# Closing layer norm: a third of the row tiles finished on ScalarE and GpSimd instead of VectorE, with a reordered output store

A Trainium2 kernel in raw Bass, reviewed for correctness before it was run.

## The reference

~~~python
import jax, jax.numpy as jnp
from jax import lax
import numpy as np
D_MODEL = 1024
BATCH = 1
SEQ = 2048
DEPTH = 1
DEC_BATCH = 8
DEC_SEQ = 1
PAST_LEN = 16384
PAGE_SIZE = 128
N_HEADS = 8
N_KV_HEADS = 2
HEAD_DIM = 64
Q_GROUP = N_HEADS // N_KV_HEADS
ATTN_DIM = N_HEADS * HEAD_DIM
KV_DIM = N_KV_HEADS * HEAD_DIM
WINDOW = 128
ATTN_BLOCK = WINDOW
ROPE_THETA = 10000.0
ATTN_SCALE = HEAD_DIM ** -0.5
CONV_CH = D_MODEL - ATTN_DIM
CONV_WIDTH = 31
MIX_DIM = ATTN_DIM + CONV_CH
IN_DIM = ATTN_DIM + 2 * KV_DIM + 2 * CONV_CH
N_GROUPS = 4
EXPERTS_PER_GROUP = 8
N_EXPERTS = N_GROUPS * EXPERTS_PER_GROUP
TOP_K_IN_GROUP = 2
D_FF_EXPERT = 256
DISPATCH_BLOCK = 128
LN_EPS = 1e-5
NEG_INF = -1e30
ALPHA = (2.0 * DEPTH) ** 0.25
BETA = (8.0 * DEPTH) ** -0.25
kernel_name = "hymba_swa_sink_conformer_hiermoe_step"
def layer_norm(x, g, b):
    xf = x.astype(jnp.float32)
    mu = jnp.mean(xf, axis=-1, keepdims=True)
    var = jnp.mean(jnp.square(xf - mu), axis=-1, keepdims=True)
    y = (xf - mu) * lax.rsqrt(var + LN_EPS) * g.astype(jnp.float32) + b.astype(jnp.float32)
    return y.astype(x.dtype)
def rope(x, pos):
    half = HEAD_DIM // 2
    inv = ROPE_THETA ** (-jnp.arange(half, dtype=jnp.float32) / half)
    ang = pos.astype(jnp.float32)[:, None] * inv
    cos = jnp.cos(ang)[:, None, :]
    sin = jnp.sin(ang)[:, None, :]
    x1 = x[..., :half].astype(jnp.float32)
    x2 = x[..., half:].astype(jnp.float32)
    return jnp.concatenate([x1 * cos - x2 * sin, x2 * cos + x1 * sin], axis=-1).astype(x.dtype)
def window_mask(qpos, kpos):
    d = qpos[..., :, None] - kpos[..., None, :]
    return (d >= 0) & (d < WINDOW) & (kpos[..., None, :] >= 0)
def attend(q, k, v, mask, sinks):
    s = jnp.einsum('...qkgd,...skd->...kgqs', q, k).astype(jnp.float32) * ATTN_SCALE
    s = jnp.where(mask, s, NEG_INF)
    sink = jnp.broadcast_to(sinks.astype(jnp.float32).reshape(N_KV_HEADS, Q_GROUP, 1, 1), s.shape[:-1] + (1,))
    p = jax.nn.softmax(jnp.concatenate([s, sink], axis=-1), axis=-1)[..., :-1]
    return jnp.einsum('...kgqs,...skd->...qkgd', p.astype(v.dtype), v)
def banded_window_attention(q, k, v, sinks):
    b, t = q.shape[0], q.shape[1]
    nblk = t // ATTN_BLOCK
    qb = q.reshape(b, nblk, ATTN_BLOCK, N_KV_HEADS, Q_GROUP, HEAD_DIM)
    def band(z):
        zp = jnp.pad(z, ((0, 0), (ATTN_BLOCK, 0), (0, 0), (0, 0)))
        zp = zp.reshape(b, nblk + 1, ATTN_BLOCK, N_KV_HEADS, HEAD_DIM)
        return jnp.concatenate([zp[:, :-1], zp[:, 1:]], axis=2)
    qpos = jnp.arange(t).reshape(nblk, ATTN_BLOCK)
    kp_all = jnp.arange(-ATTN_BLOCK, t).reshape(nblk + 1, ATTN_BLOCK)
    kpos = jnp.concatenate([kp_all[:-1], kp_all[1:]], axis=-1)
    mask = window_mask(qpos, kpos)
    out = attend(qb, band(k), band(v), mask[:, None, None], sinks)
    return out.reshape(b, t, ATTN_DIM)
def cached_window_attention(q, keys, vals, pos, sinks):
    b, t = q.shape[0], q.shape[1]
    kpos = pos[0] - WINDOW + jnp.arange(WINDOW + t)
    mask = window_mask(pos, kpos)
    out = attend(q, keys, vals, mask[None, None, None], sinks)
    return out.reshape(b, t, ATTN_DIM)
def depthwise_causal_conv(u_ext, w, bias):
    y = lax.conv_general_dilated(u_ext, w[:, None, :].astype(u_ext.dtype), window_strides=(1,),
                                 padding='VALID', dimension_numbers=('NWC', 'WIO', 'NWC'),
                                 feature_group_count=CONV_CH)
    return y + bias
def hier_moe(x2d, w_rg, w_re, w1, w3, w2):
    n = x2d.shape[0]
    lg = jnp.einsum('nd,dg->ng', x2d, w_rg).astype(jnp.float32)
    p_group = jax.nn.softmax(lg, axis=-1)
    g_idx = jnp.argmax(lg, axis=-1)
    p_g = jnp.take_along_axis(p_group, g_idx[:, None], axis=-1)[:, 0]
    le = jnp.einsum('nd,dge->nge', x2d, w_re).astype(jnp.float32)
    le_sel = jnp.take_along_axis(le, g_idx[:, None, None], axis=1)[:, 0]
    top_v, top_i = lax.top_k(le_sel, TOP_K_IN_GROUP)
    gate = p_g[:, None] * jax.nn.softmax(top_v, axis=-1)
    expert = g_idx[:, None] * EXPERTS_PER_GROUP + top_i
    nk = n * TOP_K_IN_GROUP
    e_flat = expert.reshape(-1)
    tok = jnp.arange(nk) // TOP_K_IN_GROUP
    counts = jnp.zeros((N_EXPERTS,), jnp.int32).at[e_flat].add(1)
    padded = (counts + DISPATCH_BLOCK - 1) // DISPATCH_BLOCK * DISPATCH_BLOCK
    pad_end = jnp.cumsum(padded)
    pad_start = pad_end - padded
    start = jnp.cumsum(counts) - counts
    order = jnp.argsort(e_flat, stable=True)
    e_sorted = e_flat[order]
    dest_sorted = pad_start[e_sorted] + (jnp.arange(nk) - start[e_sorted])
    dest = jnp.zeros((nk,), jnp.int32).at[order].set(dest_sorted.astype(jnp.int32))
    n_blocks = (nk + DISPATCH_BLOCK - 1) // DISPATCH_BLOCK + N_EXPERTS
    xbuf = jnp.zeros((n_blocks * DISPATCH_BLOCK, x2d.shape[1]), x2d.dtype).at[dest].set(x2d[tok])
    block_expert = jnp.clip(jnp.searchsorted(pad_end, jnp.arange(n_blocks) * DISPATCH_BLOCK, side='right'),
                            0, N_EXPERTS - 1)
    def run_block(args):
        xb, e = args
        h = jax.nn.silu(xb @ w1[e]) * (xb @ w3[e])
        return h @ w2[e]
    ybuf = lax.map(run_block, (xbuf.reshape(n_blocks, DISPATCH_BLOCK, -1), block_expert))
    y = ybuf.reshape(n_blocks * DISPATCH_BLOCK, -1)[dest].reshape(n, TOP_K_IN_GROUP, -1)
    return jnp.einsum('nk,nkd->nd', gate.astype(x2d.dtype), y)
def decoder_layer(x, pos, prev_k, prev_v, conv_prefix, w_in, b_in, sinks, conv_w, conv_b,
                  ln_conv_g, ln_conv_b, w_out, b_out, ln1_g, ln1_b, w_rg, w_re, w1, w3, w2,
                  ln2_g, ln2_b):
    nb, t, _ = x.shape
    proj = jnp.einsum('btd,de->bte', x, w_in) + b_in
    q, k, v, ca, cg = jnp.split(proj, [ATTN_DIM, ATTN_DIM + KV_DIM, ATTN_DIM + 2 * KV_DIM,
                                       ATTN_DIM + 2 * KV_DIM + CONV_CH], axis=-1)
    q = rope(q.reshape(nb, t, N_HEADS, HEAD_DIM), pos).reshape(nb, t, N_KV_HEADS, Q_GROUP, HEAD_DIM)
    k = rope(k.reshape(nb, t, N_KV_HEADS, HEAD_DIM), pos)
    v = v.reshape(nb, t, N_KV_HEADS, HEAD_DIM)
    if prev_k is None:
        attn = banded_window_attention(q, k, v, sinks)
        keys, vals = k, v
    else:
        keys = jnp.concatenate([prev_k, k], axis=1)
        vals = jnp.concatenate([prev_v, v], axis=1)
        attn = cached_window_attention(q, keys, vals, pos, sinks)
    new_k = keys[:, -WINDOW:]
    new_v = vals[:, -WINDOW:]
    u = ca * jax.nn.sigmoid(cg)
    u_ext = jnp.concatenate([conv_prefix, u], axis=1)
    conv = jax.nn.silu(layer_norm(depthwise_causal_conv(u_ext, conv_w, conv_b), ln_conv_g, ln_conv_b))
    new_conv = u_ext[:, -(CONV_WIDTH - 1):]
    mix = jnp.einsum('bte,ed->btd', jnp.concatenate([attn, conv], axis=-1), w_out) + b_out
    h = layer_norm(ALPHA * x + mix, ln1_g, ln1_b)
    f = hier_moe(h.reshape(nb * t, D_MODEL), w_rg, w_re, w1, w3, w2).reshape(nb, t, D_MODEL)
    y = layer_norm(ALPHA * h + f, ln2_g, ln2_b)
    return y, new_k, new_v, new_conv
def setup_inputs(seed: int = 0) -> dict:
    key = jax.random.key(seed)
    ks = jax.random.split(key, 24)
    def nrm(k, shape, scale):
        return jax.random.normal(k, shape, jnp.float32) * scale
    col_scale = jnp.ones((IN_DIM,), jnp.float32).at[ATTN_DIM + KV_DIM:ATTN_DIM + 2 * KV_DIM].set(BETA)
    return {
        "x_prompt": nrm(ks[0], (BATCH, SEQ, D_MODEL), 1.0),
        "x_sample": nrm(ks[1], (DEC_BATCH, DEC_SEQ, D_MODEL), 1.0),
        "cache_k": nrm(ks[2], (DEPTH, DEC_BATCH, WINDOW, N_KV_HEADS, HEAD_DIM), 1.0),
        "cache_v": nrm(ks[3], (DEPTH, DEC_BATCH, WINDOW, N_KV_HEADS, HEAD_DIM), 0.5),
        "state_conv": nrm(ks[4], (DEPTH, DEC_BATCH, CONV_WIDTH - 1, CONV_CH), 0.5),
        "w_in": nrm(ks[5], (DEPTH, D_MODEL, IN_DIM), D_MODEL ** -0.5) * col_scale,
        "b_in": nrm(ks[6], (DEPTH, IN_DIM), 0.02),
        "sinks": nrm(ks[7], (DEPTH, N_HEADS), 1.0),
        "conv_w": nrm(ks[8], (DEPTH, CONV_WIDTH, CONV_CH), CONV_WIDTH ** -0.5),
        "conv_b": nrm(ks[9], (DEPTH, CONV_CH), 0.02),
        "ln_conv_g": 1.0 + nrm(ks[10], (DEPTH, CONV_CH), 0.05),
        "ln_conv_b": nrm(ks[11], (DEPTH, CONV_CH), 0.02),
        "w_out": nrm(ks[12], (DEPTH, MIX_DIM, D_MODEL), MIX_DIM ** -0.5) * BETA,
        "b_out": nrm(ks[13], (DEPTH, D_MODEL), 0.02),
        "ln1_g": 1.0 + nrm(ks[14], (DEPTH, D_MODEL), 0.05),
        "ln1_b": nrm(ks[15], (DEPTH, D_MODEL), 0.02),
        "w_router_group": nrm(ks[16], (DEPTH, D_MODEL, N_GROUPS), D_MODEL ** -0.5),
        "w_router_expert": nrm(ks[17], (DEPTH, D_MODEL, N_GROUPS, EXPERTS_PER_GROUP), D_MODEL ** -0.5),
        "w1": nrm(ks[18], (DEPTH, N_EXPERTS, D_MODEL, D_FF_EXPERT), D_MODEL ** -0.5),
        "w3": nrm(ks[19], (DEPTH, N_EXPERTS, D_MODEL, D_FF_EXPERT), D_MODEL ** -0.5),
        "w2": nrm(ks[20], (DEPTH, N_EXPERTS, D_FF_EXPERT, D_MODEL), D_FF_EXPERT ** -0.5) * BETA,
        "ln2_g": 1.0 + nrm(ks[21], (DEPTH, D_MODEL), 0.05),
        "ln2_b": nrm(ks[22], (DEPTH, D_MODEL), 0.02),
    }
def reference(x_prompt, x_sample, cache_k, cache_v, state_conv, w_in, b_in, sinks, conv_w, conv_b,
              ln_conv_g, ln_conv_b, w_out, b_out, ln1_g, ln1_b, w_router_group, w_router_expert,
              w1, w3, w2, ln2_g, ln2_b):
    pos_p = jnp.arange(x_prompt.shape[1])
    pos_s = PAST_LEN + jnp.arange(x_sample.shape[1])
    zero_prefix = jnp.zeros((x_prompt.shape[0], CONV_WIDTH - 1, CONV_CH), x_prompt.dtype)
    yp, ys = x_prompt, x_sample
    kp_l, vp_l, cp_l, ks_l, vs_l, cs_l = [], [], [], [], [], []
    for l in range(DEPTH):
        params = (w_in[l], b_in[l], sinks[l], conv_w[l], conv_b[l], ln_conv_g[l], ln_conv_b[l],
                  w_out[l], b_out[l], ln1_g[l], ln1_b[l], w_router_group[l], w_router_expert[l],
                  w1[l], w3[l], w2[l], ln2_g[l], ln2_b[l])
        yp, kp, vp, cp = decoder_layer(yp, pos_p, None, None, zero_prefix, *params)
        ys, k_s, v_s, c_s = decoder_layer(ys, pos_s, cache_k[l], cache_v[l], state_conv[l], *params)
        kp_l.append(kp); vp_l.append(vp); cp_l.append(cp)
        ks_l.append(k_s); vs_l.append(v_s); cs_l.append(c_s)
    new_k_prompt = jnp.stack(kp_l)
    new_v_prompt = jnp.stack(vp_l)
    new_conv_prompt = jnp.stack(cp_l)
    new_k_sample = jnp.stack(ks_l)
    new_v_sample = jnp.stack(vs_l)
    new_conv_sample = jnp.stack(cs_l)
    return (yp, ys, new_k_prompt, new_v_prompt, new_conv_prompt, new_k_sample, new_v_sample, new_conv_sample)
_drawn_inputs = setup_inputs
def setup_inputs(seed=0):
    import zlib
    import numpy as np
    out = dict(_drawn_inputs(seed))
    spreads = {}
    factors = {'sinks': 59.807,
     'conv_b': 4.322,
     'ln_conv_g': 3.164,
     'ln_conv_b': 7.161,
     'ln2_b': 2.834,
     'b_out': 3.217}
    for name, (base, spread) in spreads.items():
        noise = np.random.default_rng([zlib.crc32(name.encode()), seed]).standard_normal(out[name].shape)
        drawn = base * np.exp(spread * noise) if base else spread * noise
        out[name] = __import__('jax').numpy.asarray(drawn.astype(out[name].dtype))
    for name, factor in factors.items():
        out[name] = (out[name] * factor).astype(out[name].dtype)
    return out
~~~

## The kernel before

This version passed the check below.

Parts that the change does not touch are left out, as marked.

~~~python
from contextlib import ExitStack, nullcontext
import numpy as np
import concourse.bass as bass
from concourse import mybir
F32 = mybir.dt.float32
I32 = mybir.dt.int32
U32 = mybir.dt.uint32
ALU = mybir.AluOpType
ACT = mybir.ActivationFunctionType
AX = mybir.AxisListType.X
P = 128
D = 1024
SEQ = 2048
DEC = 8
HEADS, KVH, HD = 8, 2, 64
G = HEADS // KVH
HALF = HD // 2
AD = HEADS * HD
KVD = KVH * HD
WIN = 128
CH = D - AD
TAPS = 31
IN = AD + 2 * KVD + 2 * CH
NG, EPG = 4, 8
NE = NG * EPG
FF = 256
EPS = 1e-5
ALPHA = 2.0 ** 0.25
SCALE = HD ** -0.5
NEG = -1e30
PAST = 16384
QKV = AD + 2 * KVD
KD = D // P
CC = CH // P
NT = SEQ // P
TOK = SEQ + DEC
PAIRS = 2 * TOK
U = P // 2
NU = (PAIRS + NE * U - 2) // U
NB = -(-NU // 2)
RING = 3
WR = 4
WCOLS = 2 * KD * FF + 2 * D
WINS = SEQ // 32
SPAN = 32 + TAPS - 1
CHUNKS = 16
MAXC = -(-TOK // P)
NBT = 2 * NB
assert NBT <= P
FEWEST = PAIRS // P + 1
UN = 6
CAP = MAXC * P
AW = D + 16
NR = NG + NE + 1
# ... lines 55 to 60 left out
NCONST = _n
# ... lines 62 to 123 left out
    got["wr"] = wr.reshape(P, KD * NR)
    for name in ("conv_w", "conv_b", "ln_conv_g", "ln_conv_b"):
        got.pop(name)
    got["consts"] = constants()
    got["slots"] = empty_slots()
    got["zeros"] = np.zeros((P, AW), np.float32)
    return {f"in_{name}": np.ascontiguousarray(value, dtype=np.float32) for name, value in got.items()}
def after(eng, sem, tile, per=1):
    if isinstance(tile, int) and tile < 0:
        return
    eng.wait_ge(sem, (tile + 1) * per)
SEMS = """const_in params_in wc_in0 wc_in1 wc_in2 wqkv_in w_out_in xt_in0 xt_in1 g_init ln1_in pad_in
pe_x pe_prod pair_sum d_ok a_ok xt_first c_ev sig_ok u_ok u_st ug_in toe_in0 toe_in1
pe_q q_ev kv_ev rope_q rope_k pe_T T_ev pe_scA pe_scB scA_ev scB_ev nmA_ok nmB_ok expA_ok expB_ok pA_ok pB_ok
pe_fA pe_fB ptA_ev ptB_ev pe_vB at_ev at_st pe_cv cv_ev cvd_st0 cvd_st1
cn_in0 cn_in1 am_in0 am_in1 xr_in0 xr_in1 xb_ok cstat_ok cnm_ok z_ev pe_z zl_ok zs_ok mix_ok
pe_o0 pe_o1 o0_ev o1_ev lstat_ok lrs_ok dg_ok lz_ok h_ok h_out0 h_out1 sum_out0 sum_out1 hp_in pe_hT hT_ev pe_ro ro_ev ro_nm ro_e1 ro_d ro_e2
oh_ok pe_rk rk_ev slot_ok sc_out0 sc_out1 last_out s_cache s_row s_vs
pe_smp sA_ev sm_ok s_exp s_p sD_ev s_fin sconv_ok sN_ev
early_out tab_build pe_tab eids_ok idx_ok tab_ok tab_in0 tab_in1 tab_in2 tab_in3 tab_in4 tab_in5
wu0_ok wu1_ok wd_ok pe_mid xg_in0 xg_in1 xg_in2 w0_ld w1_ld w2_ld y_out0 y_out1 pe_up pe_gT pe_dn xgT_ev a_sig g_ok gT_ev y_ev0 y_ev1
ln2_in c_in0 c_in1 c_in2 c_in3 c_in4 c_in5 c_va c_rs c_yv c_out
""".split()
def layer(nc, a, o, scratch):
    with ExitStack() as ctx:
        s = {n: ctx.enter_context(nc.semaphore(n)) for n in SEMS}
        def sb(name, cols, dt=F32, rows=P):
            return ctx.enter_context(nc.sbuf_tensor(name, [rows, cols], dt))
        def view(buf, **dims):
            names = list(dims)
            return buf.rearrange(f"p ({' '.join(names)}) -> p {' '.join(names)}", **dims)
        h_pieces, acc_dram, slots_dram, u_dram, conv_dram, at_dram = scratch
        h_dram = h_pieces.rearrange("(r j) c -> r (j c)", j=4)
        big = sb("big", 32768)
        ug = view(big[:, 0:16384], w=WINS, n=256)
        w_qkv = view(big[:, 16384:16384 + KD * QKV], k=KD, n=QKV)
        toe = [view(big[:, 22528 + 1024 * i:22528 + 1024 * (i + 1)], j=8, h=2, m=64) for i in range(2)]
        w_conv = view(big[:, 24576:32768], k=KD, n=2 * CH)
        conv_sb = view(big[:, 24576:32768], w=WINS, n=P)
        w_out = view(big[:, 0:8192], k=KD, n=D)
        wmem = big[:, 8192:32768]
        assert WR * WCOLS <= 32768 - 8192
        w_up = view(big[:, 0:2 * KD * FF], m=2, k=KD, f=FF).rearrange("p m k f -> p k m f")
        dn_copy = [big[:, 2 * KD * FF + 2 * D * i:2 * KD * FF + 2 * D * (i + 1)] for i in range(2)]
        assert 2 * KD * FF + 4 * D <= 8192
        w_dn = [view(buf, k=2, n=D) for buf in dn_copy]
        out_t = view(big[:, 0:(NT + 1) * AW], t=NT + 1, n=AW)
        const = sb("const", NCONST)
        C = {n: const[:, x:y] for n, (x, y) in _c.items()}
        ident = C["ident"]
        lnx = sb("lnx", 3 * D)
        ln_g, ln_b, bx = (lnx[:, D * i:D * (i + 1)] for i in range(3))
        b_conv, b_qkv = ln_g[:, 0:2 * CH], bx[:, 0:QKV]
        wr = sb("wr", KD * NR)
# ... lines 178 to 203 left out
        V = [take(KVD) for _ in range(3)]
# ... lines 205 to 245 left out
        NROW = DEC * (TAPS - 1) // 2
# ... lines 247 to 261 left out
        bank_T = ctx.enter_context(nc.psum_tensor("bank_T", [P, 1024], F32))
        bank_S = ctx.enter_context(nc.psum_tensor("bank_S", [P, 1024], F32))
        P0 = ctx.enter_context(nc.psum_tensor("P0", [P, 512], F32))
        P1 = ctx.enter_context(nc.psum_tensor("P1", [P, 512], F32))
        M0 = ctx.enter_context(nc.psum_tensor("M0", [P, 512], F32))
        M1 = ctx.enter_context(nc.psum_tensor("M1", [P, 512], F32))
        T8 = view(bank_T[:, :], k=KD, t=P)
        CA, CG = (P0, M0), (P1, M1)
        FOUR = ([b[:, 512 * i:512 * (i + 1)] for b in (bank_S, bank_T) for i in range(2)], [b[:, :] for b in (P0, P1, M0, M1)])
        hsum = [prod7[:, (AW - D) * i:(AW - D) * (i + 1)] for i in range(2)]
        PAIRS_IN = NT // 2 - 1
        PAIR = ((P0[:, :], P1[:, :]), (bank_S[:, 0:512], bank_S[:, 512:]))
        UP = [P0, P1, M1]
# ... lines 275 to 286 left out
        piece_idx = view(sb("piece_idx", 4 * RING, I32)[:, :], j=RING, h=2, i=2)
        tabs = sb("tabs", 6 * NE + 8)
        nblk, cum, le_b, junk0, junk1, junk2 = (tabs[:, NE * i:NE * (i + 1)] for i in range(6))
        bex, base, woff, at_b, at_e = (tabs[:, 6 * NE + i:6 * NE + i + 1] for i in range(5))
        block_q = tabs[:, 6 * NE + 5:6 * NE + 8]
        nblk_i = sb("nblk_i", 1, I32)
        ceil_i = sb("ceil_i", NE, I32)
        whole_i = sb("whole_i", NE, I32)
        cum_i = sb("cum_i", NE, I32)
        block_i = sb("block_i", 3 * NBT + 4 * UN, I32)
        idx = sb("idx", UN, I32)
        tick = sb("tick", 64, rows=1)
        c_mv = view(take(2 * (NT + 1)), t=NT + 1, n=2)
        c_ve = take(NT + 1)
        c_rs = take(NT + 1)
        c_sum = take(NT + 1)
        c_two = take(2)
        c_sq = xgT[0].rearrange("p k t -> p (k t)")
        LANDED = ((0, 1), (1, 2), (2, 4), (4, 7), (7, 12), (12, NT + 1))
        RSTD = tuple((t, min(t + 2, NT)) for t in range(0, NT, 2)) + ((NT, NT + 1),)
        LAG = 3
        def part_of(t, parts):
            return [lo <= t < hi for lo, hi in parts].index(True)
        def landed(eng, t):
            q = part_of(t, LANDED)
            lo, hi = LANDED[q]
            eng.wait_ge(s[f"c_in{q}"], 16 * (hi - lo))
        block = ctx.enter_context(nc.Block())
        CONV_IN = list(range(NT + 1))
        QKV_IN = [NT] + list(range(NT))
        OUT_IN = [NT] + list(range(NT))
        LOADS = CONV_IN + QKV_IN
        STEPS = NT + 3
        OUT = [PAIR[0]] + [PAIR[c % 2 == 0] for c in range(1, NT + 1)]
        BY_PE = (0, NT - 1, NT)
        h_parts = flat_ptB
        CHUNK_OF = [(0, 1), (2, 3)] + [(step + 2,) for step in range(2, CHUNKS - 2)]
        CHUNK_OF += [()] * (STEPS - len(CHUNK_OF))
        def rows_of(tile):
            return DEC if tile == NT else P
        def set_bank(half, i):
            at = (i % KVH) * 4 * P + (i // KVH) * 2 * P
            return (bank_S, bank_T)[half][:, at:at + 2 * P]
        def rows_at(tile, side):
            at = side * HD if tile == NT else 0
            return slice(at, at + rows_of(tile))
        def x_landed(load):
# ... lines 334 to 336 left out
        def xbuf(load):
            return (flat_ptA, flat_ptB)[load - 2] if load in (2, 3) else xT[load % 2]
        def xT_of(load):
            buf = xbuf(load)
# ... lines 341 to 344 left out
        def _(sp):
# ... lines 346 to 379 left out
            def bulk(i):
# ... lines 381 to 385 left out
                if 5 <= i <= 8:
                    rows, at = (h_dram, acc_dram)[i % 2], TOK + (i - 5) // 2 * P
                    sp.dma_start(rows[at:at + P, :], a["zeros"][:, 0:AW if i % 2 else D]).then_inc(s["early_out"], 16)
                if i == 9:
                    for src, dst in (("cache_k", "new_k_sample"), ("cache_v", "new_v_sample")):
# ... lines 391 to 471 left out
            for step in range(STEPS):
# ... lines 473 to 496 left out
                if step == 3:
                    sp.dma_start(ln_g, a["ln1_g"].partition_broadcast(P)).then_inc(s["ln1_in"], 16)
                    sp.wait_ge(s["pe_smp"], 2)
                    sp.dma_start(ln_b, a["ln1_b"].partition_broadcast(P)).then_inc(s["ln1_in"], 16)
                if CHUNKS - 1 in CHUNK_OF[step]:
                    sp.wait_ge(s["cv_ev"], CHUNKS)
                    dst = conv_dram.rearrange("(w i) (c h p) -> c h i w p", i=32, c=2, h=2)
                    for part, (lo, hi) in enumerate(((0, 16), (16, WINS))):
                        for h in range(2):
                            for c in range(2):
                                at = h * 64 + c * 32
                                sp.dma_start(dst[c, h][:, lo:hi, :], conv_sb[at:at + 32, lo:hi, :]).then_inc(s[f"cvd_st{part}"], 16)
                        if part == 0:
                            sp.wait_ge(s["pe_cv"], CHUNKS)
# ... lines 511 to 544 left out
            for c in range(NT - 2, NT + 1):
                store_sum(c)
            sp.dma_start(ln_g, a["ln2_g"].partition_broadcast(P)).then_inc(s["ln2_in"], 16)
            sp.dma_start(ln_b, a["ln2_b"].partition_broadcast(P)).then_inc(s["ln2_in"], 16)
            def list_half(b, h):
                at = sp.value_load(block_i[0:1, bass.ds(2 * b + h + 2 * NBT, 1)], min_val=0, max_val=NE * CAP - U)
# ... lines 551 to 556 left out
            for b in range(1, UN):
                list_half(b, 0)
                if b > 1:
                    list_half(b, 1)
            n_blocks = sp.value_load(nblk_i[0:1, :], min_val=FEWEST, max_val=NB)
            def replace(i, q):
                done = sp.value_load(cum_i[0:1, bass.ds((i - 1) * WR + q, 1)], min_val=1, max_val=NB + 1)
                sp.wait_ge(s["eids_ok"], 1)
                sp.wait_ge(s["pe_up"], done)
                for m in range(2):
                    load_matrix(i, q, m)
                sp.wait_ge(s["pe_dn"], done)
                load_matrix(i, q, 2)
            with sp.Fori(1, NE // WR) as i:
                for q in range(WR):
                    replace(i, q)
            sp.wait_ge(s["y_out0"], 16 * ((n_blocks + 1) // 2))
            sp.wait_ge(s["y_out1"], 16 * (n_blocks // 2))
            for t in range(NT + 1):
                n = rows_of(t)
                sp.dma_start(out_t[0:n, t], acc_dram[t * P:t * P + n, :]).then_inc(s[f"c_in{part_of(t, LANDED)}"], 16)
            for t in range(NT + 1):
                n = rows_of(t)
                after(sp, s["c_yv"], t)
                dst = o["y_sample"] if n == DEC else o["y_prompt"][t * P:(t + 1) * P, :]
                sp.dma_start(dst, out_t[0:n, t, 0:D]).then_inc(s["c_out"], 16)
            for sem, v in (("last_out", 3), ("early_out", 9), ("s_row", 3), ("c_out", NT + 1), ("h_out0", NT + 2),
                           ("h_out1", NT)):
                sp.wait_ge(s[sem], 16 * v)
        @block.tensor
        def _(pe):
            mm, tr = nc.tensor.matmul, nc.tensor.transpose
            def conv_in(i):
                lhs, n = xT_of(i), rows_of(CONV_IN[i])
                pe.wait_ge(*x_landed(i))
                after(pe, s["c_ev"], i - 2)
                for k in range(KD):
                    if i == 0 and k in (0, 2, 6):
                        pe.wait_ge(s[f"wc_in{(0, 2, 6).index(k)}"], 16)
                    mm(CA[i % 2][0:n, :], lhs[:, k, :], w_conv[:, k, 0:CH], start=(k == 0), stop=(k == KD - 1))
                    last = mm(CG[i % 2][rows_at(CONV_IN[i], 1), :], lhs[:, k, :], w_conv[:, k, CH:], start=(k == 0), stop=(k == KD - 1))
                last.then_inc(s["pe_x"], 1)
            def sample_in():
                lhs, n = xT_of(NT), DEC
                pe.wait_ge(*x_landed(NT))
# ... lines 602 to 604 left out
                for k in range(KD):
                    low, kk = k < half, k % half
                    mm(CA[0][0:n, :], lhs[:, k, :], (B11 if low else B21)[:, kk, :], start=(k == 0), stop=(k == KD - 1))
                    last = mm(CG[0][rows_at(NT, 1), :], (x_neg if low else x_sum)[:, kk, :], (T3 if low else B22)[:, kk, :],
                              start=(k == 0), stop=(k == KD - 1))
                last.then_inc(s["pe_x"], 1)
# ... lines 611 to 747 left out
            SAMPLE_DONE = {9: ("zl_ok", 1), 2: ("sA_ev", 2), 3: ("s_exp", 1), 4: ("sD_ev", 1), 5: ("s_fin", 1), 6: ("sN_ev", 1)}
# ... lines 749 to 801 left out
            for step in range(STEPS):
                t = step - 2
                I, S, VB = step <= NT, 0 <= t < NT, 0 <= t - 1 < NT
# ... lines 805 to 965 left out
        def _(act):
# ... lines 967 to 975 left out
            for i, tile in enumerate(CONV_IN):
                n = rows_of(tile)
                if tile < NT and i >= 2 and i % 2 == 0:
                    act.wait_ge(s["pe_prod"], 7 * (i // 2 - 1) + 1)
                    fn(prod1, FOUR[(i // 2 - 1) % 2][0], ACT.Copy).then_inc(s["a_ok"], 1)
                after(act, s["c_ev"], i)
                fn(cgb[i % 2][0:n, :], cgb[i % 2][0:n, :], ACT.Sigmoid).then_inc(s["sig_ok"], 1)
# ... lines 983 to 995 left out
            def sample_piece(step):
                if step == 1:
# ... lines 998 to 1003 left out
                    fn(KsT[:, :, WIN - 1], M0[:, 96:96 + DEC], ACT.Copy)
                    fn(qTs.rearrange("p g b -> p (g b)"), M0[:, 0:32], ACT.Copy).then_inc(s["sA_ev"], 1)
                elif step == 2:
                    act.wait_ge(s["pe_smp"], 2)
# ... lines 1008 to 1015 left out
                elif step == 4:
                    act.wait_ge(s["pe_smp"], 4)
                    fn(PTs, M0[:, 128:192], ACT.Copy).then_inc(s["sD_ev"], 1)
                elif step == 5:
                    act.wait_ge(s["pe_smp"], 5)
                    o_v = M0[:, 256:256 + 64].rearrange("p (b kv g) -> p kv g b", b=DEC, kv=KVH)
                    fn(mix_sT[0:HD, 0:G], o_v[0:HD, 0], ACT.Copy)
                    fn(mix_sT[HD:P, 0:G], o_v[HD:P, 1], ACT.Copy).then_inc(s["s_fin"], 1)
                elif step == 6:
                    act.wait_ge(s["pe_smp"], 6)
                    fn(cn[0][0:DEC, :], M0[0:DEC, :], ACT.Copy).then_inc(s["sN_ev"], 1)
            def normal_conv(c):
                n = rows_of(OUT_IN[c])
                after(act, s["cnm_ok"], c)
                after(act, s["pe_z"], c - 2)
                fn(z[c % 2][0:n, :], cn[c % 2][0:n, :], ACT.Identity, bias=cnm[c % 2][0:n, :],
                   scale=crs[c % 2][0:n, :]).then_inc(s["z_ev"], 1)
            def swish_conv(c):
                n = rows_of(OUT_IN[c])
                after(act, s["zl_ok"], c)
                fn(zsig[:, :, 0:n], zlin[:, :, 0:n], ACT.Sigmoid).then_inc(s["zs_ok"], 1)
            def scale_h(c):
                n = rows_of(OUT_IN[c])
                after(act, s["dg_ok"], c)
                after(act, s["lrs_ok"], c)
                fn(r[c % 2][0:n, :], r[c % 2][0:n, :], ACT.Copy, scale=lrs[0:n, :]).then_inc(s["lz_ok"], 1)
            def gate_exps(c):
                n = rows_of(OUT_IN[c])
                after(act, s["ro_nm"], c)
                fn(eg4[0:n, :], lg8[0:n, 0:NG], ACT.Exp, bias=ngm[0:n, :], scale=1.0, accum_out=gsum[0:n, :]).then_inc(s["ro_e1"], 1)
                after(act, s["ro_d"], c)
                fn(re2[0:n, :], rd[0:n, :], ACT.Exp).then_inc(s["ro_e2"], 1)
            def turned_h(c):
                n = rows_of(OUT_IN[c])
                after(act, s["pe_hT"], BY_PE.index(c))
                after(act, s["pe_ro"], c - 1)
                fn(hT[:, :, 0:n], T8[:, :, 0:n], ACT.Copy).then_inc(s["hT_ev"], 1)
            for step in range(STEPS):
                t = step - 2
                S, VB = 0 <= t < NT, 0 <= t - 1 < NT
                if S:
# ... lines 1057 to 1059 left out
                    fn(qT.rearrange("p g t -> p (g t)"), bank_S[:, 0:AD], ACT.Copy)
                    fn(kT2[:, (t % 2) * P:(t % 2 + 1) * P], bank_S[:, AD:AD + P], ACT.Copy).then_inc(s["T_ev"], 1)
                if VB:
                    after(act, s["pe_vB"], t - 1)
                    after(act, s["at_st"], t - 2, per=16)
                    fn(at_sb, M0[:, :], ACT.Copy).then_inc(s["at_ev"], 1)
                if S:
                    exps(smA, 0, s["nmA_ok"], s["expA_ok"], t)
# ... lines 1068 to 1074 left out
                if S:
                    after(act, s["pe_fA"], t)
                    fn(ptA.rearrange("p i w t -> p (i w t)"), bank_T[:, :], ACT.Copy).then_inc(s["ptA_ev"], 1)
                if step == NT + 1:
                    swish_conv(1)
                for chunk in CHUNK_OF[step]:
                    after(act, s["pe_cv"], chunk)
                    fn(conv_sb[:, :, chunk * 8:chunk * 8 + 8], M1[:, :].rearrange("p (j w) -> p w j", j=8),
                       ACT.Copy).then_inc(s["cv_ev"], 1)
                if S:
                    after(act, s["pe_fB"], t)
                    fn(ptB.rearrange("p i w t -> p (i w t)"), bank_S[:, :], ACT.Copy).then_inc(s["ptB_ev"], 1)
                if step == NT:
                    normal_conv(1)
# ... lines 1089 to 1115 left out
            def result(b, j, j6):
# ... lines 1117 to 1120 left out
                at = j * AW
                fn(ye[:, at:at + 512], bank_S[:, 0:512], ACT.Copy, scale=own[:, j6, 1:2], accum_out=ye[:, at + D:at + D + 1]).then_inc(s["y_ev0"], 1)
            def second_unit(b):
                loaded = act.value_load(block_i[0:1, bass.ds(2 * b + 1, 1)], min_val=16, max_val=16 * NE)
                off = act.value_load(block_i[0:1, bass.ds(2 * b + 1 + NBT, 1)], min_val=0, max_val=(WR - 1) * WCOLS)
                return loaded, off
            def copy_up(b, parts):
# ... lines 1128 to 1130 left out
                for part in parts:
# ... lines 1132 to 1136 left out
                    src = wmem[:, bass.ds(off, 2 * KD * FF)].rearrange("p (m k f) -> p m k f", m=2, k=KD)[:, :, ks, :]
                    fn(w_up.rearrange("p k m f -> p m k f")[:, :, ks, :], src, ACT.Copy).then_inc(s[f"wu{part}_ok"], 1)
            def copy_down(b):
                loaded, off = second_unit(b)
                act.wait_ge(s["w2_ld"], loaded)
                after(act, s["pe_dn"], b - 1)
                fn(dn_copy[b % 2], wmem[:, bass.ds(off + 2 * KD * FF, 2 * D)], ACT.Copy).then_inc(s["wd_ok"], 1)
            slots(0, 0, (1,))
            slots(1, 1, (1,))
# ... lines 1146 to 1148 left out
            def where(b):
                return nullcontext() if b < FEWEST else act.If(b < n_blocks)
            for b in range(NB):
                if b + 1 < NB:
                    with where(b + 1):
                        copy_up(b + 1, (0,))
                with where(b):
                    gated(b, b % RING)
                if b + 1 < NB:
                    with where(b + 1):
                        copy_up(b + 1, (1,))
                if b:
                    with where(b - 1):
                        result(b - 1, (b - 1) % RING, (b - 1) % UN)
                if b + 1 < NB:
                    with where(b + 1):
                        copy_down(b + 1)
                if b + UN < NB:
                    with where(b + UN):
                        slots(b + UN, b % UN)
            with where(NB - 1):
                result(NB - 1, (NB - 1) % RING, (NB - 1) % UN)
            for t in range(NT + 1):
                n = rows_of(t)
                mean, sq = c_mv[0:n, t, 0:1], c_sum[0:n, t:t + 1]
                landed(act, t)
                fn(c_two[0:n, :], out_t[0:n, t, D:D + 2], ACT.Copy, scale=1.0 / D, accum_out=mean)
                act.drain()
                fn(c_sq[0:n, :], out_t[0:n, t, 0:D], ACT.Square, bias=mean, scale=-1.0, accum_out=sq)
                act.drain()
                fn(c_ve[0:n, t:t + 1], sq, ACT.Identity, bias=C["eps"][0:n, :], scale=1.0 / D).then_inc(s["c_va"], 1)
        @block.vector
        def _(v):
            tt, ts, stt = nc.vector.tensor_tensor, nc.vector.tensor_scalar, nc.vector.scalar_tensor_tensor
            cp, ttr = nc.vector.tensor_copy, nc.vector.tensor_tensor_reduce
            v.memset(lg8, NEG)
            v.memset(counts[:, :], 0.0)
            v.wait_ge(s["params_in"], 16 * (5 + DEC))
            v.wait_ge(s["const_in"], 16)
            ts(nsink[:, :], nsink[:, :], -1.0, None, ALU.mult)
            ts(s_ns, s_ns, -1.0, None, ALU.mult)
            def gated_in(i):
                n, b = rows_of(CONV_IN[i]), i % 2
                after(v, s["sig_ok"], i)
                v.drain()
                tt(u[b][0:n, :], u[b][0:n, :], cgb[b][0:n, :], ALU.mult).then_inc(s["u_ok"], 1)
            def evict_in(i):
                n, b = rows_of(CONV_IN[i]), i % 2
                side = rows_at(CONV_IN[i], 1)
                after(v, s["pe_x"], i)
                tt(cgb[b][0:n, :], CG[b][side, :], b_conv[side, CH:], ALU.add)
                after(v, s["u_st"], i - 2, per=16)
                tt(u[b][0:n, :], CA[b][0:n, :], b_conv[0:n, 0:CH], ALU.add).then_inc(s["c_ev"], 1)
# ... lines 1202 to 1231 left out
            gated_in(0)
            tt(T4, B21, T2, ALU.subtract).then_inc(s["d_ok"], 1)
            evict_in(1)
            tt(T3, B22, B12, ALU.subtract).then_inc(s["d_ok"], 1)
            gated_in(1)
            for p in range(PAIRS_IN):
# ... lines 1238 to 1240 left out
            def softmax_max(half, smx, sem_pe, sem_ev, sem_nm, sem_flip, t):
# ... lines 1242 to 1252 left out
                v.drain()
                tt(dd[:, c0:c0 + G], nm[:, c0:c0 + G], nsink[:, c0:c0 + G], ALU.subtract).then_inc(sem_nm, 1)
            def softmax_norm(half, smx, sem_exp, sem_ok, t):
                after(v, sem_exp, t)
# ... lines 1257 to 1287 left out
            def sample_max():
# ... lines 1289 to 1292 left out
                v.drain()
                tt(s_dd, s_nm, s_ns, ALU.subtract).then_inc(s["sm_ok"], 1)
            def sample_norm():
                v.wait_ge(s["s_exp"], 1)
# ... lines 1297 to 1340 left out
            def norm_h(c):
# ... lines 1342 to 1348 left out
                v.drain()
                stt(r[b][0:n, :], r[b][0:n, :], lmv[0:n, 0:1], ln_g[0:n, :], ALU.subtract, ALU.mult).then_inc(s["dg_ok"], 1)
            def flip_h(c):
                v.wait_ge(s["hp_in"], 64 * c)
# ... lines 1353 to 1355 left out
            def finish_h(c):
                n, b = rows_of(OUT_IN[c]), c % 2
                v.drain()
                after(v, s["lrs_ok"], c)
                stt(r[b][0:n, :], r[b][0:n, :], lrs[0:n, :], ln_b[0:n, :], ALU.mult, ALU.add).then_inc(s["h_ok"], 1)
            def route_top(c):
                n = rows_of(OUT_IN[c])
# ... lines 1363 to 1385 left out
                after(v, s["ro_e2"], c - 1)
                tt(rd[0:n, :], v8[0:n, 1:2], v8[0:n, 0:1], ALU.subtract).then_inc(s["ro_d"], 1)
                v.drain()
                cp(e2s[c % 2][0:n, :], ei_u[0:n, 0:2])
# ... lines 1390 to 1415 left out
            def route_slot(c):
# ... lines 1417 to 1420 left out
                v.drain()
                stt(slot_i[b][0:n, :], e2s[b][0:n, :], float(CAP), r2s[0:n, :], ALU.mult, ALU.add).then_inc(s["slot_ok"], 1)
            for step in range(STEPS):
                t = step - 2
                I, S = step <= NT, 0 <= t < NT
# ... lines 1426 to 1511 left out
            v.drain()
            stt(slot_i[NT % 2][0:n, :], e2s[NT % 2][0:n, :], float(CAP), r2s[0:n, :], ALU.mult, ALU.add).then_inc(s["slot_ok"], 1)
            ts(whole_i[:, :], ceil_i[:, :], 6, None, ALU.arith_shift_right)
            v.drain()
# ... lines 1516 to 1522 left out
            E = NE - 1
# ... lines 1524 to 1558 left out
            def flip_rows(b, j, n):
                v.wait_ge(s[f"xg_in{j}"], 64 * n + (64 if j else 16))
                after(v, s["pe_up"], b - RING + 1)
                nc.vector.transpose(xgT[j].rearrange("p k (i t) -> p i k t", i=4),
# ... lines 1563 to 1585 left out
            for b in range(UN):
# ... lines 1587 to 1589 left out
                swiglu(b, b % RING)
                listed(b + RING, b % RING, (b + RING) % UN, (b + RING) // UN, (b - RING) // 2 if b >= RING else None)
                if b:
                    result(b - 1, (b - 1) % RING, b - 1, (b - 1 - RING) // 2 if b > RING else None)
            with v.Fori(1, (NB + UN) // UN) as i:
                for j in range(UN):
                    b = i * UN + j
                    with v.If(b - 1 < n_blocks):
                        turned(b - 1)
                    with v.If(b + 1 < n_blocks):
                        flip_rows(b + 1, (j + 1) % RING, 2 * i + (j + 1) // RING)
                    with v.If(b < n_blocks):
                        swiglu(b, j % RING)
                    with v.If(b + RING < n_blocks):
                        listed(b + RING, j % RING, (j + RING) % UN, i + (j + RING) // UN, 3 * i + (j - RING) // 2)
                    with v.If(b - 1 < n_blocks):
                        result(b - 1, (j - 1) % RING, (j - 1) % UN, 3 * i + (j - 1 - RING) // 2)
            def centred(t):
                n = rows_of(t)
                after(v, s["c_va"], t)
                zz = out_t[0:n, t, 0:D]
                stt(zz, zz, c_mv[0:n, t, 0:1], ln_g[0:n, :], ALU.subtract, ALU.mult)
            def finished(t):
                n = rows_of(t)
                v.wait_ge(s["c_rs"], 1 + part_of(t, RSTD))
                v.drain()
                zz = out_t[0:n, t, 0:D]
                stt(zz, zz, c_rs[0:n, t:t + 1], ln_b[0:n, :], ALU.mult, ALU.add).then_inc(s["c_yv"], 1)
            v.wait_ge(s["ln2_in"], 32)
            for step in range(NT + 1 + LAG):
                if step <= NT:
                    centred(step)
                if step >= LAG:
                    finished(step - LAG)
        @block.gpsimd
        def _(g):
            gtt, gts, gcp = nc.gpsimd.tensor_tensor, nc.gpsimd.tensor_scalar, nc.gpsimd.tensor_copy
            g.memset(tick[:, :], 0.0)
            g.memset(V[2], 0.0)
            g.memset(kT2[:, P:2 * P], 0.0)
            g.drain()
            g.memset(big[96:P, 0:16384], 1.0).then_inc(s["g_init"], 1)
            g.drain()
            def sums(p):
                half = KD // 2
                lower, upper = xT_of(2 * p + 3), xT_of(2 * p + 2)
                A11, A12, A21, A22 = lower[:, 0:half, :], lower[:, half:, :], upper[:, 0:half, :], upper[:, half:, :]
                for i in (2 * p + 2, 2 * p + 3):
                    g.wait_ge(*x_landed(i))
                before = 7 * (p - 1)
                if p:
                    g.wait_ge(s["pe_prod"], before + 2)
                gtt(S3, A11, A21, ALU.subtract).then_inc(s["pair_sum"], 1)
                if p:
                    g.wait_ge(s["pe_prod"], before + 5)
                gtt(S1, A21, A22, ALU.add).then_inc(s["pair_sum"], 1)
                g.drain()
                if p:
                    g.wait_ge(s["pe_prod"], before + 6)
                gtt(S2, S1, A11, ALU.subtract).then_inc(s["pair_sum"], 1)
                g.drain()
                if p:
                    g.wait_ge(s["pe_prod"], before + 7)
                gtt(S4, A12, S2, ALU.subtract).then_inc(s["pair_sum"], 1)
            for p in range(PAIRS_IN):
                sums(p)
# ... lines 1656 to 1658 left out
            gts(x_neg, xs[:, 0:half, :], -1.0, None, ALU.mult)
            gtt(x_sum, xs[:, 0:half, :], xs[:, half:, :], ALU.add).then_inc(s["pair_sum"], 1)
            col = [1]
            def hold_ge(sem, value):
# ... lines 1663 to 1682 left out
            def rstd_h(c):
# ... lines 1684 to 1686 left out
                g.drain()
                gtt(lrs[0:n, :], lve[0:n, :], C["mhalf"][0:n, :], ALU.pow).then_inc(s["lrs_ok"], 1)
            def bias_x(c):
                b = c % 2
                g.wait_ge(s[f"xr_in{b}"], 16 * (c // 2 + 1) + 16 * (1 - b))
                gtt(xb[b], xb[b], bx, ALU.add).then_inc(s["xb_ok"], 1)
            def scatter(c):
                n, b = rows_of(OUT_IN[c]), c % 2
# ... lines 1695 to 1700 left out
            def bias_h(c):
                n = rows_of(OUT_IN[c])
                after(g, s["lz_ok"], c)
                gtt(r[c % 2][0:n, :], r[c % 2][0:n, :], ln_b[0:n, :], ALU.add).then_inc(s["h_ok"], 1)
            rstd_conv(0)
            rstd_conv(1)
# ... lines 1707 to 1736 left out
            def add_rows(b, j, j6, turn):
                hold(s["y_ev0"], b)
                hold(s["y_ev1"], b)
                if not isinstance(turn, int) or turn:
                    hold_ge(s[f"y_out{j6 % 2}"], 16 * turn)
                g.indirect_dma_start(acc_dram, bass.IndirectOffsetOnAxis(ap=idx[:, j6:j6 + 1], axis=0),
                                     ye[:, j * AW:(j + 1) * AW], None, compute_op=ALU.add).then_inc(s[f"y_out{j6 % 2}"], 16)
            hold_ge(s["tab_ok"], 1)
            gcp(idx[:, 0:1], own[:, 0, 0:1]).then_inc(s["idx_ok"], 1)
            hold_ge(s["idx_ok"], 1)
            g.indirect_dma_start(xg[0], None, h_dram, bass.IndirectOffsetOnAxis(ap=idx[:, 0:1], axis=0)).then_inc(s["xg_in0"], 16)
            for b in range(1, RING):
                gather(b, b, b)
            for b in range(UN):
                gather(b + RING, b % RING, (b + RING) % UN)
                if b:
                    add_rows(b - 1, (b - 1) % RING, b - 1, (b - 1) // 2)
            with g.Fori(1, (NB + UN) // UN) as i:
                for j in range(UN):
                    b = i * UN + j
                    with g.If(b + RING < n_blocks):
                        gather(b + RING, j % RING, (j + RING) % UN)
                    with g.If(b - 1 < n_blocks):
                        add_rows(b - 1, (j - 1) % RING, (j - 1) % UN, 3 * i + (j - 1) // 2)
            for m in range(3):
                g.wait_ge(s[f"w{m}_ld"], 16 * NE)
            for lo, hi in RSTD:
                n = rows_of(lo)
                after(g, s["c_va"], hi - 1)
                gtt(c_rs[0:n, lo:hi], c_ve[0:n, lo:hi], C["mhalf"][0:n, :].broadcast_to([n, hi - lo]), ALU.pow).then_inc(s["c_rs"], 1)
INS = {
    "x_prompt": (SEQ, D), "x_sample": (DEC, D), "cache_k": (DEC, WIN, KVD), "cache_v": (DEC, WIN, KVD),
    "state_conv": (DEC, TAPS - 1, CH), "w_in": (D, IN), "b_in": (1, IN), "sinks": (1, HEADS),
    "conv_w": (TAPS, CH), "conv_b": (1, CH), "ln_conv_g": (1, CH), "ln_conv_b": (1, CH), "w_out": (D, D),
    "b_out": (1, D), "ln1_g": (1, D), "ln1_b": (1, D), "w_router_group": (D, NG), "w_router_expert": (D, NE),
    "w1": (NE, D, FF), "w3": (NE, D, FF), "w2": (NE, FF, D), "ln2_g": (1, D), "ln2_b": (1, D),
}
OUTS = {
    "y_prompt": ((SEQ, D), (1, SEQ, D)), "y_sample": ((DEC, D), (DEC, 1, D)),
    "new_k_prompt": ((WIN, KVD), (1, 1, WIN, KVH, HD)), "new_v_prompt": ((WIN, KVD), (1, 1, WIN, KVH, HD)),
    "new_conv_prompt": ((TAPS - 1, CH), (1, 1, TAPS - 1, CH)),
    "new_k_sample": ((DEC, WIN, KVD), (1, DEC, WIN, KVH, HD)),
    "new_v_sample": ((DEC, WIN, KVD), (1, DEC, WIN, KVH, HD)),
    "new_conv_sample": ((DEC, TAPS - 1, CH), (1, DEC, TAPS - 1, CH)),
}
def kernel(**inputs):
    import concourse.bacc as bacc
    from concourse.bass_utils import run_bass_kernel_spmd
    nc = bacc.Bacc("TRN2", target_bir_lowering=False, num_devices=1)
    arrays, a = laid_out(inputs), {}
    for name, value in arrays.items():
        a[name[3:]] = nc.dram_tensor(name, value.shape, F32, kind="ExternalInput").ap()
    o = {name: nc.dram_tensor(f"out_{name}", flat, F32, kind="ExternalOutput").ap()
         for name, (flat, _) in OUTS.items()}
    h_dram = nc.dram_tensor("h_rows", (4 * (TOK + 2 * P), D // 4), F32, kind="Internal").ap()
    acc_dram = nc.dram_tensor("sum_rows", (TOK + 2 * P, AW), F32, kind="Internal").ap()
    slots_dram = nc.dram_tensor("slot_rows", (NE * CAP, 2), F32, kind="Internal").ap()
    u_dram = nc.dram_tensor("u_rows", (SEQ + 32, CH), F32, kind="Internal").ap()
    conv_dram = nc.dram_tensor("conv_rows", (SEQ, CH), F32, kind="Internal").ap()
    at_dram = nc.dram_tensor("attn_cols", (NT, P, AD), F32, kind="Internal").ap()
# ... lines 1797 to 1800 left out
~~~

## The change

The last phase normalises 17 row tiles, and VectorE does both elementwise passes on every one of them. The change takes the second pass of five tiles, 2, 5, 8, 11 and 14, off VectorE. ScalarE multiplies those tiles by the reciprocal deviation and GpSimd adds `ln_b`, chained by the new semaphores `c_ct`, `c_sc` and `c_yb`. The sync engine stores tiles in the order `STORED`, so that a tile on the longer path does not hold back the tiles that finish before it.

~~~diff
--- before.py
+++ after.py
@@ -141,9 +141,9 @@
 oh_ok pe_rk rk_ev slot_ok sc_out0 sc_out1 last_out s_cache s_row s_vs
 pe_smp sA_ev sm_ok s_exp s_p sD_ev s_fin sconv_ok sN_ev
 early_out tab_build pe_tab eids_ok idx_ok tab_ok tab_in0 tab_in1 tab_in2 tab_in3 tab_in4 tab_in5
 wu0_ok wu1_ok wd_ok pe_mid xg_in0 xg_in1 xg_in2 w0_ld w1_ld w2_ld y_out0 y_out1 pe_up pe_gT pe_dn xgT_ev a_sig g_ok gT_ev y_ev0 y_ev1
-ln2_in c_in0 c_in1 c_in2 c_in3 c_in4 c_in5 c_va c_rs c_yv c_out
+ln2_in c_in0 c_in1 c_in2 c_in3 c_in4 c_in5 c_va c_rs c_yv c_ct c_sc c_yb c_out
 """.split()
 def layer(nc, a, o, scratch):
     with ExitStack() as ctx:
         s = {n: ctx.enter_context(nc.semaphore(n)) for n in SEMS}
@@ -304,8 +304,11 @@
         c_sq = xgT[0].rearrange("p k t -> p (k t)")
         LANDED = ((0, 1), (1, 2), (2, 4), (4, 7), (7, 12), (12, NT + 1))
         RSTD = tuple((t, min(t + 2, NT)) for t in range(0, NT, 2)) + ((NT, NT + 1),)
         LAG = 3
+        SHARED = (2, 5, 8, 11, 14)
+        STORED = [t for q in range(0, NT - 1, 3) for t in (q, q + 1, q - 1)[0 if q else 0:3 if q else 2]] + [NT - 1, NT - 2, NT]
+        assert sorted(STORED) == list(range(NT + 1))
         def part_of(t, parts):
             return [lo <= t < hi for lo, hi in parts].index(True)
         def landed(eng, t):
             q = part_of(t, LANDED)
@@ -574,11 +577,14 @@
             sp.wait_ge(s["y_out1"], 16 * (n_blocks // 2))
             for t in range(NT + 1):
                 n = rows_of(t)
                 sp.dma_start(out_t[0:n, t], acc_dram[t * P:t * P + n, :]).then_inc(s[f"c_in{part_of(t, LANDED)}"], 16)
-            for t in range(NT + 1):
+            for t in STORED:
                 n = rows_of(t)
-                after(sp, s["c_yv"], t)
+                if t in SHARED:
+                    after(sp, s["c_yb"], SHARED.index(t))
+                else:
+                    after(sp, s["c_yv"], t - sum(q < t for q in SHARED))
                 dst = o["y_sample"] if n == DEC else o["y_prompt"][t * P:(t + 1) * P, :]
                 sp.dma_start(dst, out_t[0:n, t, 0:D]).then_inc(s["c_out"], 16)
             for sem, v in (("last_out", 3), ("early_out", 9), ("s_row", 3), ("c_out", NT + 1), ("h_out0", NT + 2),
                            ("h_out1", NT)):
@@ -1167,8 +1173,13 @@
                     with where(b + UN):
                         slots(b + UN, b % UN)
             with where(NB - 1):
                 result(NB - 1, (NB - 1) % RING, (NB - 1) % UN)
+            def scaled(t):
+                zz = out_t[:, t, 0:D]
+                act.wait_ge(s["c_rs"], 1 + part_of(t, RSTD))
+                after(act, s["c_ct"], SHARED.index(t))
+                fn(zz, zz, ACT.Copy, scale=c_rs[:, t:t + 1]).then_inc(s["c_sc"], 1)
             for t in range(NT + 1):
                 n = rows_of(t)
                 mean, sq = c_mv[0:n, t, 0:1], c_sum[0:n, t:t + 1]
                 landed(act, t)
@@ -1176,8 +1187,10 @@
                 act.drain()
                 fn(c_sq[0:n, :], out_t[0:n, t, 0:D], ACT.Square, bias=mean, scale=-1.0, accum_out=sq)
                 act.drain()
                 fn(c_ve[0:n, t:t + 1], sq, ACT.Identity, bias=C["eps"][0:n, :], scale=1.0 / D).then_inc(s["c_va"], 1)
+                if t - 2 in SHARED:
+                    scaled(t - 2)
         @block.vector
         def _(v):
             tt, ts, stt = nc.vector.tensor_tensor, nc.vector.tensor_scalar, nc.vector.scalar_tensor_tensor
             cp, ttr = nc.vector.tensor_copy, nc.vector.tensor_tensor_reduce
@@ -1607,9 +1620,11 @@
             def centred(t):
                 n = rows_of(t)
                 after(v, s["c_va"], t)
                 zz = out_t[0:n, t, 0:D]
-                stt(zz, zz, c_mv[0:n, t, 0:1], ln_g[0:n, :], ALU.subtract, ALU.mult)
+                last = stt(zz, zz, c_mv[0:n, t, 0:1], ln_g[0:n, :], ALU.subtract, ALU.mult)
+                if t in SHARED:
+                    last.then_inc(s["c_ct"], 1)
             def finished(t):
                 n = rows_of(t)
                 v.wait_ge(s["c_rs"], 1 + part_of(t, RSTD))
                 v.drain()
@@ -1618,9 +1633,9 @@
             v.wait_ge(s["ln2_in"], 32)
             for step in range(NT + 1 + LAG):
                 if step <= NT:
                     centred(step)
-                if step >= LAG:
+                if step >= LAG and step - LAG not in SHARED:
                     finished(step - LAG)
         @block.gpsimd
         def _(g):
             gtt, gts, gcp = nc.gpsimd.tensor_tensor, nc.gpsimd.tensor_scalar, nc.gpsimd.tensor_copy
@@ -1759,12 +1774,17 @@
                     with g.If(b - 1 < n_blocks):
                         add_rows(b - 1, (j - 1) % RING, (j - 1) % UN, 3 * i + (j - 1) // 2)
             for m in range(3):
                 g.wait_ge(s[f"w{m}_ld"], 16 * NE)
+            g.wait_ge(s["ln2_in"], 32)
             for lo, hi in RSTD:
                 n = rows_of(lo)
                 after(g, s["c_va"], hi - 1)
                 gtt(c_rs[0:n, lo:hi], c_ve[0:n, lo:hi], C["mhalf"][0:n, :].broadcast_to([n, hi - lo]), ALU.pow).then_inc(s["c_rs"], 1)
+                for q, t in enumerate(SHARED):
+                    if lo <= t + 3 < hi:
+                        after(g, s["c_sc"], q)
+                        gtt(out_t[:, t, 0:D], out_t[:, t, 0:D], ln_b, ALU.add).then_inc(s["c_yb"], 1)
 INS = {
     "x_prompt": (SEQ, D), "x_sample": (DEC, D), "cache_k": (DEC, WIN, KVD), "cache_v": (DEC, WIN, KVD),
     "state_conv": (DEC, TAPS - 1, CH), "w_in": (D, IN), "b_in": (1, IN), "sinks": (1, HEADS),
     "conv_w": (TAPS, CH), "conv_b": (1, CH), "ln_conv_g": (1, CH), "ln_conv_b": (1, CH), "w_out": (D, D),
~~~

## The check

The check is the build for the chip, then a run in the instruction-level simulator with its race detector on. The run must end, and the outputs must be finite and agree with the reference within bounds. The ways it can end:

A. it passes
B. a data race: two accesses to the same memory (SBUF, PSUM or DRAM) that nothing orders, a PSUM bank conflict among them
C. a semaphore race: a wait that different increments can meet, or an increment or clear that is not ordered with a wait and can change what the wait sees
D. deadlock or hang: instructions wait on each other for ever, whether the build finds the cycle, the simulator stops, or the run times out
E. NaN or inf turns up in an output or on the way
F. wrong values: finite, but they differ from the reference by more than the check allows
G. a read of memory that was never written or still holds another tile's data, or an access out of bounds
H. the build refuses the kernel: no space, an operand or instruction that the hardware rules do not allow, or a check of the builder such as low-precision accumulation
I. the chip stops the program with an error

## The review, before the run

**Constants.** `NT = SEQ // P` is 16, so tiles run 0..16 and tile 16 holds the 8 decode rows. `RSTD` is (0,2), (2,4), (4,6), (6,8), (8,10), (10,12), (12,14), (14,16), (16,17). `STORED` evaluates to 0,1,3,4,2,6,7,5,9,10,8,12,13,11,15,14,16, a permutation, so its assert holds.

**VectorE.** `centred` runs for all 17 tiles and increments `c_ct` on the five shared ones, in order. `finished` skips the shared tiles, so `c_yv` reaches 12. The store waits for `t - sum(q < t for q in SHARED)` plus one. That is 1 for tile 0, 3 for tile 3, 11 for tile 15 and 12 for tile 16, all matching.

**ScalarE.** `scaled(t - 2)` runs after the statistics of tiles 4, 7, 10, 13 and 16. It needs `c_rs` at 2, 3, 5, 6 and 8. Those values need `c_va` at 4, 6, 10, 12 and 16, and ScalarE has already issued 5, 8, 11, 14 and 17. No cycle forms here, and `c_sc` reaches 5.

**GpSimd: the least trusted place.** The bias add runs only under `if lo <= t + 3 < hi`, inside the loop over `RSTD`. Each shared tile must therefore match one part:
- t=2: 5 lies in (4,6). It waits for `c_sc` 1, which ScalarE gives after tile 4 with `c_rs` 2 already posted. Fine.
- t=5: 8 lies in (8,10). Fine.
- t=8: 11 lies in (10,12). It waits for `c_sc` 3, which needs `c_rs` 5 from the part before. Fine.
- t=11: 14 lies in (14,16). It waits for `c_sc` 4, which needs `c_rs` 6. Fine.
- t=14: 17 lies in no part. The last part is (16,17), and `16 <= 17 < 17` is false.

The fifth add is never emitted, so `c_yb` ends at 4. The sync engine reaches tile 14 as the second last entry of `STORED` and executes `after(sp, s["c_yb"], SHARED.index(t))`, which is `wait_ge(c_yb, 5)`. Nothing else increments `c_yb`. The sync engine waits for ever, tiles 14 and 16 are never stored, and `c_out` never reaches 16·17. No later code flushes the remaining tile.

**Ordering of the shared data.** On a shared tile of `out_t`, ScalarE's Square read precedes VectorE's write through `c_va`. VectorE to ScalarE is ordered by `c_ct`, ScalarE to GpSimd by `c_sc`, and GpSimd to the store by `c_yb`. `c_rs` columns are written by GpSimd and read by ScalarE behind `c_rs`. No race found.

**`ln_b`.** GpSimd now reads it, and the added `g.wait_ge(s["ln2_in"], 32)` covers both parameter loads.

**Semaphore races.** `c_ct`, `c_sc` and `c_yb` each have one incrementing engine, in program order, with no clear.

**Semaphore count.** The list grows from 152 to 155, under the 256 per core that the Trainium skill's overview page gives.

**Legality.** Copy with a per-partition `scale` already appears in `scale_h`. The GpSimd add takes SBUF operands only, and in-place fp32 adds already appear in `bias_x`. All shared tiles have 128 rows, so `out_t[:, t, 0:D]` and `c_rs[:, t:t + 1]` are fully written.

**Numerics.** ((x − mean)·g)·rstd + b keeps the earlier order of operations, so the values would agree if the program ended.

Nothing earlier in the program changed, so the missing increment should be the first failure.

Chances: A 3%, B 2%, C 1%, D 91%, E 0.5%, F 1%, G 0.5%, H 1%, I 0%.

Forecast: D

## The result

The version deadlocked.

~~~text
DeadlockException: Deadlock detected!
simulate(): machine quiescent with 5 timeline(s) still parked — deadlock:
  core 0 I-1052: parked on SemWait { wait: SyncWait { sync_type: semaphore, id: 253, ant_name: Some("c_yb"), wait_mode: sem_ge_imm, wait_value: Some(5), wait_reg: None }, receive_overhead_ns: 0 }
  core 0 I-16904: parked on SemWait { wait: SyncWait { sync_type: semaphore, id: 97, ant_name: Some("barrier_Pool_Activation_PE_DVE_SP_release"), wait_mode: sem_ge_imm, wait_value: Some(1), wait_reg: None }, receive_overhead_ns: 4 }
  core 0 I-16906: parked on SemWait { wait: SyncWait { sync_type: semaphore, id: 97, ant_name: Some("barrier_Pool_Activation_PE_DVE_SP_release"), wait_mode: sem_ge_imm, wait_value: Some(1), wait_reg: None }, receive_overhead_ns: 12 }
  core 0 I-16908: parked on SemWait { wait: SyncWait { sync_type: semaphore, id: 97, ant_name: Some("barrier_Pool_Activation_PE_DVE_SP_release"), wait_mode: sem_ge_imm, wait_value: Some(1), wait_reg: None }, receive_overhead_ns: 11 }
  core 0 I-16912: parked on SemWait { wait: SyncWait { sync_type: semaphore, id: 96, ant_name: Some("barrier_Pool_Activation_PE_DVE_SP_gather"), wait_mode: sem_ge_imm, wait_value: Some(4), wait_reg: None }, receive_overhead_ns: 8 }
  The program has branches, so an instruction said to be still to come may never run.
  Core 0: SP is stuck at I-1052 (DMACopy, kernel.py:588): c_yb (Sem253) is 4 and must be >= 5. Everything found on this core that adds to it has run; PL I-16895 (TensorTensor, kernel.py:1786) is the last in program order.
  Core 0: DVE is stuck at I-16908 (EventSemaphore, just after kernel.py:1632): barrier_Pool_Activation_PE_DVE_SP_release (Sem97) is 0 and must be >= 1. PL I-16913 (EventSemaphore) would add 4, but comes 1 instruction after I-16912, where PL is stuck.
  Core 0: PE is stuck at I-16906 (EventSemaphore): barrier_Pool_Activation_PE_DVE_SP_release (Sem97) is 0 and must be >= 1. PL I-16913 (EventSemaphore) would add 4, but comes 1 instruction after I-16912, where PL is stuck.
  Core 0: ACT is stuck at I-16904 (EventSemaphore, just after kernel.py:1181): barrier_Pool_Activation_PE_DVE_SP_release (Sem97) is 0 and must be >= 1. PL I-16913 (EventSemaphore) would add 4, but comes 1 instruction after I-16912, where PL is stuck.
  Core 0: PL is stuck at I-16912 (EventSemaphore, just after kernel.py:1782): barrier_Pool_Activation_PE_DVE_SP_gather (Sem96) is 3 and must be >= 4. SP I-16909 (Drain) would add 1, but comes 6 instructions after I-1052, where SP is stuck.
~~~

## The repair

A later version passed the same check. Against the failing version:

~~~diff
--- before.py
+++ after.py
@@ -1775,19 +1775,19 @@
                         add_rows(b - 1, (j - 1) % RING, (j - 1) % UN, 3 * i + (j - 1) // 2)
             for m in range(3):
                 g.wait_ge(s[f"w{m}_ld"], 16 * NE)
             g.wait_ge(s["ln2_in"], 32)
             for lo, hi in RSTD:
                 n = rows_of(lo)
                 after(g, s["c_va"], hi - 1)
                 gtt(c_rs[0:n, lo:hi], c_ve[0:n, lo:hi], C["mhalf"][0:n, :].broadcast_to([n, hi - lo]), ALU.pow).then_inc(s["c_rs"], 1)
                 for q, t in enumerate(SHARED):
-                    if lo <= t + 3 < hi:
+                    if lo <= min(t + 3, NT) < hi:
                         after(g, s["c_sc"], q)
                         gtt(out_t[:, t, 0:D], out_t[:, t, 0:D], ln_b, ALU.add).then_inc(s["c_yb"], 1)
 INS = {
     "x_prompt": (SEQ, D), "x_sample": (DEC, D), "cache_k": (DEC, WIN, KVD), "cache_v": (DEC, WIN, KVD),
     "state_conv": (DEC, TAPS - 1, CH), "w_in": (D, IN), "b_in": (1, IN), "sinks": (1, HEADS),
     "conv_w": (TAPS, CH), "conv_b": (1, CH), "ln_conv_g": (1, CH), "ln_conv_b": (1, CH), "w_out": (D, D),
     "b_out": (1, D), "ln1_g": (1, D), "ln1_b": (1, D), "w_router_group": (D, NG), "w_router_expert": (D, NE),
     "w1": (NE, D, FF), "w3": (NE, D, FF), "w2": (NE, FF, D), "ln2_g": (1, D), "ln2_b": (1, D),
 }
~~~

## Why

**The lines.** GpSimd adds `ln_b` to the five tiles of `SHARED = (2, 5, 8, 11, 14)` inside its loop over `RSTD`, behind this test:

`if lo <= t + 3 < hi:`

`NT` is 16, so `RSTD` covers tiles 0 to 16 and ends with `(NT, NT + 1)`, which is (16,17). The shifted values `t + 3` are 5, 8, 11, 14 and 17. The first four fall in (4,6), (8,10), (10,12) and (14,16). The value 17 falls in no part. The add for tile 14 is therefore never emitted, and `c_yb` gets four increments.

**Waiter and holder in code order.** On the sync engine, `STORED` ends in `[NT - 1, NT - 2, NT]`, so tile 14 is the sixteenth of 17 stores and tile 16 comes after it. Tile 14 executes `after(sp, s["c_yb"], SHARED.index(t))`. The index is 4 and `after` adds one, so the wait is for 5. The end-of-block barrier comes later on this engine.

On GpSimd, the last `c_yb` increment is the tile 11 add, in part (14,16). Part (16,17) then emits its `c_va` wait and the `ALU.pow` but no add, and the barrier follows.

So the sync engine waits for a fifth increment that no engine's program contains. GpSimd has already gone past its loop and waits at the barrier for the sync engine.

**The tool agrees.**
- SP is stuck at the store: "c_yb (Sem253) is 4 and must be >= 5. Everything found on this core that adds to it has run".
- The last adder named is at `kernel.py:1786`, which is the bias add.
- GpSimd is parked "just after kernel.py:1782", the `ALU.pow`, so no add followed the last part.
- ScalarE is parked after line 1181, the multiply in `scaled`, and VectorE after line 1632 in `finished`. Both had completed their share.
- GpSimd's gather stands at 3 of 4, and the missing one is SP's Drain, behind the stuck store. ScalarE, VectorE and TensorE wait for the release that GpSimd would give next. These four are consequences.

**The repair.** One expression changes, to `if lo <= min(t + 3, NT) < hi:`. Tile 14 now maps to 16 and lands in (16,17). The other four values are below 16 and keep their parts.

The new add waits for `c_sc` at 5. ScalarE gives that in `scaled(14)` after its seventeenth `c_va`, once `c_rs` is 8. GpSimd posts `c_rs` 8 in part (14,16), before it reaches part (16,17), so no new cycle forms.

This is a cure. The missing addition of `ln_b` is now performed and increments `c_yb` to 5. The repaired version passed the check. Lowering the wait on the sync engine instead would end the hang but would store tile 14 without its bias, since no add for it is emitted (not run).

**Lines without a part in it.** The order in `STORED`, the `c_ct` and `c_sc` counts, the `c_yv` renumbering and the added `ln2_in` wait stayed unchanged in the passing version.

**Not settled.** Nothing shown says whether the new division of work is faster.

## On a chip

Yes, it would hang: the wait for `c_yb` at 5 sits in the sync engine's own instruction stream, and no instruction supplies the fifth increment. This rests on the code and on the Trainium skill's page "Debugging Trainium Hangs", which lists unsatisfiable semaphore waits as a cause of kernel hangs. No chip run is shown.

## The review in hindsight

The review was right, in both letter and cause. The deciding step was to take each member of `SHARED` through the `RSTD` test with numbers, ending in "`16 <= 17 < 17` is false", and then to match `c_yb` at 4 against the wait of 5. It also predicted correctly that tiles 14 and 16 would stay unstored.

One side check was thin. "The list grows from 152 to 155, under the 256 per core" compares only this kernel's own names with the hardware total. The tool gives `c_yb` the id 253, and the barriers use 96 and 97, so some ids belong to others. `c_yb` is the 154th of the 155 names. If ids are handed out in order, the list starts at 100 and ends at 254, which leaves far less room than 101. The build did accept it, so the conclusion held.

## What to carry to other kernels

When work is emitted only if a shifted index falls inside a list of ranges, evaluate the test for every member, and above all for the last one, where the shift can run past the final range. Then count the increments actually emitted and compare them with the largest wait on that semaphore. In a deadlock report, start from the parked wait whose adders have all run; engines parked at the closing barrier are usually consequences of it.
